# Attention P·V stage: four token tiles of a head pair grouped into one pass, with the transposed probabilities held until then

A Trainium2 kernel in Tile, reviewed for correctness before it was run.

## The reference

~~~python
import jax, jax.numpy as jnp
from jax import lax
import numpy as np
D_MODEL = 1024
BATCH = 1
SEQ = 512
DEPTH = 1
N_GROUPS_A = 8
GROUP_DIM_A = 64
WIDTH_A = N_GROUPS_A * GROUP_DIM_A
CHUNK = 128
N_HEADS_B = 8
HEAD_DIM_B = 64
WIDTH_B = N_HEADS_B * HEAD_DIM_B
MOBA_BLOCK = 256
MOBA_TOPK = 3
Q_BLOCK = 64
ROPE_THETA = 10000.0
D_FF = 2816
CONV_WIDTH = 3
DEEPNORM_ALPHA = (2.0 * DEPTH) ** 0.25
DEEPNORM_BETA = (8.0 * DEPTH) ** -0.25
LN_EPS = 1e-5
PROJ_WIDTH = 2 * WIDTH_A + 3 * WIDTH_B + 2 * D_MODEL
kernel_name = "hybrid_sgu_moba_convffn_deepnorm"
def layer_norm(x, g, b):
    xf = x.astype(jnp.float32)
    mu = jnp.mean(xf, axis=-1, keepdims=True)
    xc = xf - mu
    var = jnp.mean(jnp.square(xc), axis=-1, keepdims=True)
    y = xc * lax.rsqrt(var + LN_EPS) * g.astype(jnp.float32) + b.astype(jnp.float32)
    return y.astype(x.dtype)
def rope(x):
    s, dh = x.shape[1], x.shape[3]
    half = dh // 2
    inv_freq = ROPE_THETA ** (-jnp.arange(half, dtype=jnp.float32) / half)
    ang = jnp.arange(s, dtype=jnp.float32)[:, None] * inv_freq[None, :]
    cos = jnp.cos(ang)[None, :, None, :]
    sin = jnp.sin(ang)[None, :, None, :]
    xf = x.astype(jnp.float32)
    x1, x2 = xf[..., :half], xf[..., half:]
    out = jnp.concatenate([x1 * cos - x2 * sin, x2 * cos + x1 * sin], axis=-1)
    return out.astype(x.dtype)
def spatial_gating(u, v, ln_g, ln_b, w_s, b_s):
    bsz, s, _ = u.shape
    nc = s // CHUNK
    vn = layer_norm(v, ln_g, ln_b).reshape(bsz, nc, CHUNK, N_GROUPS_A, GROUP_DIM_A)
    w_causal = jnp.tril(w_s)
    mixed = jnp.einsum('gts,bcsgd->bctgd', w_causal, vn) + b_s.T[:, :, None]
    return u * mixed.reshape(bsz, s, WIDTH_A)
def moba_attention(q, k, v):
    bsz, s, h, dh = q.shape
    nb = -(-s // MOBA_BLOCK)
    pad = nb * MOBA_BLOCK - s
    qh = q.transpose(0, 2, 1, 3)
    kh = jnp.pad(k.transpose(0, 2, 1, 3), ((0, 0), (0, 0), (0, pad), (0, 0)))
    vh = jnp.pad(v.transpose(0, 2, 1, 3), ((0, 0), (0, 0), (0, pad), (0, 0)))
    k_blocks = kh.reshape(bsz, h, nb, MOBA_BLOCK, dh)
    v_blocks = vh.reshape(bsz, h, nb, MOBA_BLOCK, dh)
    k_mean = jnp.mean(k_blocks.astype(jnp.float32), axis=3)
    n_sel = min(MOBA_TOPK, nb)
    scale = dh ** -0.5
    b_idx = jnp.arange(bsz)[:, None, None, None]
    h_idx = jnp.arange(h)[None, :, None, None]
    def one_block(qb):
        q0 = qb * Q_BLOCK
        q_blk = lax.dynamic_slice_in_dim(qh, q0, Q_BLOCK, axis=2)
        own = q0 // MOBA_BLOCK
        q_pos = q0 + jnp.arange(Q_BLOCK)
        gate = jnp.einsum('bhqd,bhnd->bhqn', q_blk.astype(jnp.float32), k_mean)
        gate = jnp.where(jnp.arange(nb) < own, gate, -jnp.inf)
        _, idx = lax.top_k(gate, n_sel)
        sel_ok = jnp.arange(n_sel) < own
        k_sel = k_blocks[b_idx, h_idx, idx]
        v_sel = v_blocks[b_idx, h_idx, idx]
        s_sel = jnp.einsum('bhqd,bhqnkd->bhqnk', q_blk, k_sel).astype(jnp.float32) * scale
        s_sel = jnp.where(sel_ok[:, None], s_sel, -jnp.inf).reshape(bsz, h, Q_BLOCK, n_sel * MOBA_BLOCK)
        k_own = lax.dynamic_slice_in_dim(kh, own * MOBA_BLOCK, MOBA_BLOCK, axis=2)
        v_own = lax.dynamic_slice_in_dim(vh, own * MOBA_BLOCK, MOBA_BLOCK, axis=2)
        k_pos = own * MOBA_BLOCK + jnp.arange(MOBA_BLOCK)
        s_own = jnp.einsum('bhqd,bhkd->bhqk', q_blk, k_own).astype(jnp.float32) * scale
        s_own = jnp.where(k_pos[None, :] <= q_pos[:, None], s_own, -jnp.inf)
        p = jax.nn.softmax(jnp.concatenate([s_sel, s_own], axis=-1), axis=-1).astype(v.dtype)
        p_sel = p[..., :n_sel * MOBA_BLOCK].reshape(bsz, h, Q_BLOCK, n_sel, MOBA_BLOCK)
        p_own = p[..., n_sel * MOBA_BLOCK:]
        return (jnp.einsum('bhqnk,bhqnkd->bhqd', p_sel, v_sel)
                + jnp.einsum('bhqk,bhkd->bhqd', p_own, v_own))
    outs = lax.map(one_block, jnp.arange(s // Q_BLOCK))
    return outs.transpose(1, 0, 3, 2, 4).reshape(bsz, s, h * dh)
def token_mixer(x, w_in, b_gate, sgu_ln_g, sgu_ln_b, w_spatial, b_spatial,
                w_branch_a, w_branch_b, w_out):
    bsz, s, _ = x.shape
    proj = x @ w_in
    cuts = [WIDTH_A, 2 * WIDTH_A, 2 * WIDTH_A + WIDTH_B, 2 * WIDTH_A + 2 * WIDTH_B,
            2 * WIDTH_A + 3 * WIDTH_B, 2 * WIDTH_A + 3 * WIDTH_B + D_MODEL]
    u_a, v_a, q_b, k_b, v_b, g_a, g_b = jnp.split(proj, cuts, axis=-1)
    y_a = spatial_gating(jax.nn.gelu(u_a, approximate=False), jax.nn.gelu(v_a, approximate=False),
                         sgu_ln_g, sgu_ln_b, w_spatial, b_spatial)
    q_b = rope(q_b.reshape(bsz, s, N_HEADS_B, HEAD_DIM_B))
    k_b = rope(k_b.reshape(bsz, s, N_HEADS_B, HEAD_DIM_B))
    v_b = v_b.reshape(bsz, s, N_HEADS_B, HEAD_DIM_B)
    y_b = moba_attention(q_b, k_b, v_b)
    gate_a = jax.nn.sigmoid(g_a + b_gate[:D_MODEL])
    gate_b = jax.nn.sigmoid(g_b + b_gate[D_MODEL:])
    merged = gate_a * (y_a @ w_branch_a) + gate_b * (y_b @ w_branch_b)
    return merged @ w_out
def conv_ffn(x, w_up, conv_w, conv_b, w_down):
    h = x @ w_up
    c = h.shape[-1]
    h = lax.conv_general_dilated(h, conv_w[:, None, :], window_strides=(1,),
                                 padding=[(CONV_WIDTH - 1, 0)],
                                 dimension_numbers=('NWC', 'WIO', 'NWC'),
                                 feature_group_count=c) + conv_b
    a, g = jnp.split(h, 2, axis=-1)
    return (jax.nn.gelu(a, approximate=False) * g) @ w_down
def setup_inputs(seed: int = 0) -> dict:
    key = jax.random.key(seed)
    ks = jax.random.split(key, 20)
    f32 = jnp.float32
    nrm = lambda k, shape, sc: jax.random.normal(k, shape, f32) * sc
    L = DEPTH
    return {
        "x": nrm(ks[0], (BATCH, SEQ, D_MODEL), 1.0),
        "w_in": nrm(ks[1], (L, D_MODEL, PROJ_WIDTH), D_MODEL ** -0.5),
        "b_gate": nrm(ks[2], (L, 2 * D_MODEL), 0.01),
        "sgu_ln_g": 1.0 + nrm(ks[3], (L, WIDTH_A), 0.01),
        "sgu_ln_b": nrm(ks[4], (L, WIDTH_A), 0.01),
        "w_spatial": nrm(ks[5], (L, N_GROUPS_A, CHUNK, CHUNK), CHUNK ** -0.5),
        "b_spatial": 1.0 + nrm(ks[6], (L, N_GROUPS_A, CHUNK), 0.01),
        "w_branch_a": nrm(ks[7], (L, WIDTH_A, D_MODEL), WIDTH_A ** -0.5 * DEEPNORM_BETA),
        "w_branch_b": nrm(ks[8], (L, WIDTH_B, D_MODEL), WIDTH_B ** -0.5 * DEEPNORM_BETA),
        "w_out": nrm(ks[9], (L, D_MODEL, D_MODEL), D_MODEL ** -0.5 * DEEPNORM_BETA),
        "ln1_g": 1.0 + nrm(ks[10], (L, D_MODEL), 0.01),
        "ln1_b": nrm(ks[11], (L, D_MODEL), 0.01),
        "w_up": nrm(ks[12], (L, D_MODEL, 2 * D_FF), D_MODEL ** -0.5),
        "conv_w": nrm(ks[13], (L, CONV_WIDTH, 2 * D_FF), CONV_WIDTH ** -0.5),
        "conv_b": nrm(ks[14], (L, 2 * D_FF), 0.01),
        "w_down": nrm(ks[15], (L, D_FF, D_MODEL), D_FF ** -0.5 * DEEPNORM_BETA),
        "ln2_g": 1.0 + nrm(ks[16], (L, D_MODEL), 0.01),
        "ln2_b": nrm(ks[17], (L, D_MODEL), 0.01),
    }
def reference(x, w_in, b_gate, sgu_ln_g, sgu_ln_b, w_spatial, b_spatial, w_branch_a,
              w_branch_b, w_out, ln1_g, ln1_b, w_up, conv_w, conv_b, w_down, ln2_g, ln2_b):
    for l in range(DEPTH):
        mix = token_mixer(x, w_in[l], b_gate[l], sgu_ln_g[l], sgu_ln_b[l], w_spatial[l],
                          b_spatial[l], w_branch_a[l], w_branch_b[l], w_out[l])
        x = layer_norm(DEEPNORM_ALPHA * x + mix, ln1_g[l], ln1_b[l])
        ffn = conv_ffn(x, w_up[l], conv_w[l], conv_b[l], w_down[l])
        x = layer_norm(DEEPNORM_ALPHA * x + ffn, ln2_g[l], ln2_b[l])
    return x
_first_inputs = setup_inputs
def setup_inputs(seed=0):
    import zlib
    import numpy as np
    out = dict(_first_inputs(seed))
    spreads = {}
    factors = {'b_gate': 8.0,
     'sgu_ln_g': 8.0,
     'sgu_ln_b': 8.0,
     'b_spatial': 8.0,
     'ln1_g': 5.549,
     'ln1_b': 5.374,
     'conv_b': 8.0,
     'ln2_g': 5.712,
     'ln2_b': 5.744}
    for name, (base, spread) in spreads.items():
        noise = np.random.default_rng([zlib.crc32(name.encode()), seed]).standard_normal(out[name].shape)
        drawn = base * np.exp(spread * noise) if base else spread * noise
        out[name] = __import__('jax').numpy.asarray(drawn.astype(out[name].dtype))
    for name, factor in factors.items():
        out[name] = (out[name] * factor).astype(out[name].dtype)
    return out
_narrow_inputs = setup_inputs
def setup_inputs(seed=0):
    out = dict(_narrow_inputs(seed))
    wider = {'sgu_ln_g': 12.0,
     'sgu_ln_b': 12.0,
     'b_spatial': 8.0,
     'ln1_g': 4.87,
     'ln1_b': 4.82,
     'conv_b': 3.52,
     'ln2_g': 6.45,
     'ln2_b': 6.43}
    for name, times in wider.items():
        mean = out[name].mean()
        out[name] = (mean + times * (out[name] - mean)).astype(out[name].dtype)
    return out
_drawn_inputs = setup_inputs
def setup_inputs(seed=0):
    import zlib
    import numpy as np
    out = dict(_drawn_inputs(seed))
    spreads = {}
    factors = {}
    for name, (base, spread) in spreads.items():
        noise = np.random.default_rng([zlib.crc32(name.encode()), seed]).standard_normal(out[name].shape)
        drawn = base * np.exp(spread * noise) if base else spread * noise
        out[name] = __import__('jax').numpy.asarray(drawn.astype(out[name].dtype))
    for name, factor in factors.items():
        out[name] = (out[name] * factor).astype(out[name].dtype)
    return out
~~~

## The kernel before

This version passed the check below.

~~~python
from collections import deque
from contextlib import ExitStack
from functools import partial
import numpy as np
import concourse.bass as bass
import concourse.tile as tile
from concourse import mybir
from concourse._compat import with_exitstack
from concourse.masks import make_identity
F32 = mybir.dt.float32
F32R = mybir.dt.float32r
AF = mybir.ActivationFunctionType
ALU = mybir.AluOpType
AX = mybir.AxisListType
P = 128
S = 512
TT = S // P
D = 1024
KT = D // P
W = 512
NG = 8
NH = 8
HD = 64
HP = NH // 2
FF = 2816
NP = FF // P
ALPHA = float(2.0 ** 0.25)
EPS = 1e-5
THETA = 10000.0
CH = 1024
RAW_BUFS = 4
SPLIT_BUFS = 3
WAKE = 8
N_TOK = 5
C_GATE = 4 * N_TOK
C_BRANCH = C_GATE + 16
C_OUT = C_BRANCH + 8
C_UP = C_OUT + 8
C_DOWN = C_UP + 2 * NP
NQ = NP // 2
GROUPS = [(p, min(2, NQ - p)) for p in range(0, NQ, 2)]
TAIL = 3
NZ = 8
FIRST = [(w, g) for g in range(len(GROUPS))
         for w in (("B11", "Tq", "T3", "T2") if g < len(GROUPS) - 1 else ("T2", "B11", "T3", "Tq"))]
EARLY = {12: ("B21", 0), 16: ("B21", 1)}
LAST = [("B22", g) for g in range(TAIL, len(GROUPS))]
DOWN = []
for _n, _key in enumerate(FIRST):
    DOWN += [EARLY[_n], _key] if _n in EARLY else [_key]
DOWN += [("B21", g) for g in range(2, len(GROUPS))] + [("B22", g) for g in range(len(GROUPS))]
AT = {key: C_DOWN + i for i, key in enumerate(DOWN)}
N_CHUNKS = C_DOWN + len(DOWN)
PLAIN = {"B11": 0, "B12": 1, "B22": 2, "B21": 3}
SUMS = {"Tq": 0, "T3": 1, "T2": 2}
@with_exitstack
def decoder_layer(ctx: ExitStack, tc: tile.TileContext, wts, wd, xT, x, rope, wsp, par, sgu_gb, ln_gb, out):
    nc = tc.nc
    ctx.enter_context(tc.manual_schedule())
    const = ctx.enter_context(tc.tile_pool(name="const", bufs=1))
    big = ctx.enter_context(tc.tile_pool(name="big", bufs=18))
    ring = ctx.enter_context(tc.tile_pool(name="ring", bufs=SPLIT_BUFS))
    raws = ctx.enter_context(tc.tile_pool(name="raws", bufs=RAW_BUFS))
    t4 = ctx.enter_context(tc.tile_pool(name="t4", bufs=4))
    small = ctx.enter_context(tc.tile_pool(name="small", bufs=4))
    dram = ctx.enter_context(tc.tile_pool(name="dram", bufs=1, space=bass.MemoryType.DRAM))
    psum = ctx.enter_context(tc.tile_pool(name="psum", bufs=1, space=bass.MemoryType.PSUM))
    def unit(shape, dt, name):
        return big.tile(shape, dt, tag="u", name=name)
    def bank(i, name):
        return psum.tile([P, 512], F32, tag=f"bank{i}", name=name)
    def f32(ap):
        return ap.bitcast(F32)
    def split(hi, lo, src, sub=nc.vector):
        nc.scalar.activation(hi, src, AF.Copy)
        sub.tensor_sub(lo, src, f32(hi))
    fill = deque()
    def tick(n=1):
        for _ in range(min(n, len(fill))):
            fill.popleft()()
    def flush():
        tick(len(fill))
    prm = const.tile([P, 208], F32, name="prm")
    bg = prm[:, 0:16]
    bs = prm[:, 16:24]
    cw = prm[:, 24:24 + 132].rearrange("p (k f) -> p k f", k=3)
    cb = prm[:, 156:200]
    tabs = unit([P, 2, 4, 4, 64], F32, "tabs")
    sgb = tabs[:, 1].rearrange("p a b c -> p (a b c)")
    wt = unit([P, 2, NG, P], F32, "wt")
    raw, whl = {}, {}
    state = {"dma": 0, "split": 0}
    resident = set(range(C_OUT + 4, C_OUT + 8)) | {C_UP + 3} | {AT[key] for key in list(EARLY.values()) + LAST}
    with_chunk = {
        5: lambda: nc.sync.dma_start(tabs[:, 0], rope),
        8: lambda: nc.sync.dma_start(sgb, sgu_gb.partition_broadcast(P)),
        9: lambda: nc.sync.dma_start(wt[:, 0], wsp),
        10: lambda: nc.sync.dma_start(prm, par),
    }
    sums = dram.tile([3, P, NQ * 512], F32, name="sums")
    sum4 = dram.tile([2, P, NQ * 512], F32, name="sum4")
    fvs = dram.tile([NQ - NZ, P, 2, 3, 256], F32, name="fvs")
    x1s = dram.tile([2, P, 2 * D], F32, name="x1s")
    def source(i):
        if i < C_DOWN:
            return wts[i]
        w, g = DOWN[i - C_DOWN]
        p, n = GROUPS[g]
        at = wd[PLAIN[w]] if w in PLAIN else sums[SUMS[w]]
        return at[:, p * 512:(p + n) * 512]
    def issue(n):
        while state["dma"] < min(n, N_CHUNKS):
            i = state["dma"]
            raw[i] = raws.tile([P, CH], F32, tag="raw", name=f"raw{i}")
            if i == 0:
                for kk in range(2):
                    c = slice(kk * 512, (kk + 1) * 512)
                    nc.sync.dma_start(raw[i][:, c], wts[i][:, c])
            else:
                s = source(i)
                nc.sync.dma_start(raw[i][:, :s.shape[1]], s)
            if i in with_chunk:
                with_chunk[i]()
            state["dma"] += 1
    def split_to(n, sub=nc.vector):
        while state["split"] < min(n, N_CHUNKS):
            i = state["split"]
            issue(i + 1)
            if i in resident:
                t = unit([P, 2, CH], F32R, f"res{i}")
                h, l = t[:, 0], t[:, 1]
            else:
                h = ring.tile([P, CH], F32R, tag="wh", name=f"wh{i}")
                l = ring.tile([P, CH], F32R, tag="wl", name=f"wl{i}")
            n_c = source(i).shape[1]
            split(h[:, :n_c], l[:, :n_c], raw.pop(i)[:, :n_c], sub)
            whl[i] = (h, l)
            state["split"] += 1
            issue(i + 1 + RAW_BUFS)
    def chunk(i, ahead=3):
        split_to(i + ahead)
        return whl.pop(i)
    def mm3(ps, wh, wl, ah, al, w_moving, start, stop):
        if w_moving:
            nc.tensor.matmul(ps, ah, wh, start=start, stop=False)
            nc.tensor.matmul(ps, ah, wl, start=False, stop=False)
            nc.tensor.matmul(ps, al, wh, start=False, stop=stop)
        else:
            nc.tensor.matmul(ps, wh, ah, start=start, stop=False)
            nc.tensor.matmul(ps, wh, al, start=False, stop=False)
            nc.tensor.matmul(ps, wl, ah, start=False, stop=stop)
    def hl_tiles(name, n):
        ts = [unit([P, 2, 2, 512], F32R, f"{name}{i}") for i in range(n)]
        hi = lambda k: ts[k // 2][:, k % 2, 0]
        lo = lambda k: ts[k // 2][:, k % 2, 1]
        return ts, hi, lo
    ident = const.tile([P, P], F32, name="ident")
    make_identity(nc, ident)
    wake = bank(7, "wake")
    for i in range(WAKE):
        nc.tensor.matmul(wake[:, 0:P], ident, ident, start=True, stop=True)
    xs, xh, xl = hl_tiles("xT", KT // 2)
    xraw = [t4.tile([P, 2, 512], F32, tag="t4", name=f"xr{i}") for i in range(KT // 2)]
    nc.scalar.dma_start(xraw[0][:, 0], xT[:, 0])
    issue(1)
    nc.scalar.dma_start(xraw[0][:, 1], xT[:, 1])
    for i in range(1, KT // 2):
        nc.sync.dma_start(xraw[i], xT[:, 2 * i:2 * i + 2])
        issue(min(i + 1, RAW_BUFS))
    issue(RAW_BUFS)
    mask = const.tile([P, P], F32, name="mask")
    nc.gpsimd.memset(mask, 0.0)
    nc.gpsimd.affine_select(mask, mask, pattern=[[-1, P]], compare_op=ALU.is_ge, fill=-3.0e38,
                            base=0, channel_multiplier=1)
    mhalf = const.tile([P, TT], F32, name="mhalf")
    nc.gpsimd.memset(mhalf, -0.5)
    def first_splits():
        h = ring.tile([P, CH], F32R, tag="wh", name="wh0")
        l = ring.tile([P, CH], F32R, tag="wl", name="wl0")
        r = raw.pop(0)
        for kk in range(2):
            c = slice(kk * 512, (kk + 1) * 512)
            nc.scalar.activation(xh(kk), xraw[0][:, kk], AF.Copy)
            nc.vector.tensor_copy(h[:, c], r[:, c])
            nc.vector.tensor_sub(l[:, c], r[:, c], f32(h[:, c]))
            nc.vector.tensor_sub(xl(kk), xraw[0][:, kk], f32(xh(kk)))
        whl[0] = (h, l)
        state["split"] = 1
        issue(1 + RAW_BUFS)
    def proj_block(b, banks, hooks, done=None):
        for j in range(4):
            if b == 0:
                if j == 0:
                    first_splits()
                if j + 1 < 4:
                    split(xs[j + 1][:, :, 0], xs[j + 1][:, :, 1], xraw[j + 1])
            h, l = chunk(4 * b + j, 2 if b == 0 and j < 2 else 3)
            if j in hooks:
                hooks[j]()
            tok = lambda t: slice(t * P, (t + 1) * P)
            wc = lambda kk: slice(kk * 512, (kk + 1) * 512)
            if b == 0 and j == 0:
                for a, w in ((xh, h), (xh, l), (xl, h)):
                    for t in range(TT):
                        nc.tensor.matmul(banks[t], a(0)[:, tok(t)], w[:, wc(0)], start=(a is xh and w is h), stop=False)
            for i in range(2 * TT):
                kk, t = (i // TT, i % TT) if j < 3 else (i % 2, i // 2)
                k = 2 * j + kk
                if b == 0 and k == 0:
                    continue
                mm3(banks[t], h[:, wc(kk)], l[:, wc(kk)], xh(k)[:, tok(t)], xl(k)[:, tok(t)], True,
                    k == 0, k == KT - 1)
                tick()
                if k == KT - 1 and done:
                    done(t)
        flush()
    def whole(banks):
        return [((ps, 0, 512),) for ps in banks]
    def banks_of(name, ids):
        return [bank(i, f"{name}{t}") for t, i in enumerate(ids)]
    def rope_tile(ps, t, which, r, m):
        cosT, sinT = tabs[:, 0, 2 * which, t], tabs[:, 0, 2 * which + 1, t]
        pv, rv, mv = (z.rearrange("p (h d) -> p h d", h=NH) for z in (ps, r[:, t], m[:, t]))
        nc.vector.tensor_mul(mv[:, :, 0:32], pv[:, :, 32:64], sinT[:, None, 0:32].to_broadcast([P, NH, 32]))
        nc.vector.tensor_mul(mv[:, :, 32:64], pv[:, :, 0:32], sinT[:, None, 32:64].to_broadcast([P, NH, 32]))
        nc.vector.tensor_mul(rv, pv, cosT[:, None, :].to_broadcast([P, NH, HD]))
        nc.gpsimd.tensor_add(r[:, t], r[:, t], m[:, t])
    halves = ((slice(0, 64), slice(64, 128)), (slice(64, 128), slice(0, 64)))
    qs, kd, kl = [], [], []
    def put_q(z, tok):
        for (own, other), d in zip(halves, qs):
            nc.scalar.activation(d[own, :, tok], z[own], AF.Copy)
            nc.vector.tensor_sub(d[other, :, tok], z[own], f32(d[own, :, tok]))
    def put_k(z, tok):
        for (own, other), d, e in zip(halves, kd, kl):
            nc.scalar.activation(d[own, :, tok], z[own], AF.Copy)
            nc.vector.tensor_sub(e[own, :, tok], z[own], f32(d[own, :, tok]))
            nc.scalar.activation(d[other, :, tok], f32(d[own, :, tok]), AF.Copy)
            nc.vector.tensor_copy(e[other, :, tok], f32(e[own, :, tok]))
    def head_transpose(r, t, b, name, put):
        rv = r[:, t].rearrange("p (a k) -> p a k", a=HP)
        got = {}
        def one(hp):
            if hp == 0:
                got["ps"] = bank(b, name).rearrange("p (a k) -> p a k", a=HP)
            nc.tensor.transpose(got["ps"][:, hp], rv[:, hp], ident)
            if hp == HP - 1:
                nc.scalar.activation(rv, got["ps"], AF.Copy)
                put(rv, slice(t * P, (t + 1) * P))
        return [partial(one, hp) for hp in range(HP)]
    def rope_hooks(src, which, name, put, ids):
        r = unit([P, TT, 512], F32, f"{name}r")
        def ropes():
            m = unit([P, TT, 512], F32, f"{name}m")
            for t in range(TT):
                rope_tile(src[t], t, which, r, m)
        def transposes(ts):
            for t in ts:
                fill.extend(head_transpose(r, t, ids[t], f"{name}t{t}", put))
        return {0: ropes, 1: lambda: transposes((0, 1)), 2: lambda: transposes((2, 3))}
    units = [(hp, t) for hp in range(HP) for t in range(TT)]
    live, Y = {}, {}
    def qk(n, b0):
        hp, t = units[n]
        N = (t + 1) * P
        sc = [bank(b0 + s, f"s{n}_{s}") for s in range(2)]
        nm = small.tile([P, 2], F32, tag="nm", name=f"nm{n}")
        sm = small.tile([P, 2], F32, tag="sm", name=f"sm{n}")
        pr = t4.tile([P, 2, 512], F32, tag="t4", name=f"p{n}")
        def one():
            for s in range(2):
                q = qs[s][:, hp, t * P:(t + 1) * P]
                nc.tensor.matmul(sc[s][:, :N], q, kd[s][:, hp, :N], start=True, stop=False)
                nc.tensor.matmul(sc[s][:, :N], q, kl[s][:, hp, :N], start=False, stop=True)
            for s in range(2):
                nc.vector.tensor_add(sc[s][:, N - P:N], sc[s][:, N - P:N], mask)
                nc.vector.tensor_reduce(nm[:, s:s + 1], sc[s][:, :N], axis=AX.X, op=ALU.max, negate=True)
                nc.scalar.activation(pr[:, s, :N], sc[s][:, :N], AF.Exp, bias=nm[:, s:s + 1], accum_out=sm[:, s:s + 1])
            rc = small.tile([P, 2], F32, tag="rc", name=f"rc{n}")
            nc.vector.reciprocal(rc, sm)
            for s in range(2):
                nc.vector.tensor_scalar(pr[:, s, :N], pr[:, s, :N], rc[:, s:s + 1], None, op0=ALU.mult)
            live[n] = pr
        return [one]
    def pt(n, b0):
        hp, t = units[n]
        N = (t + 1) * P
        def one():
            ps, pr = [bank(b0 + s, f"tp{n}_{s}") for s in range(2)], live[n]
            tr = t4.tile([P, 2, 512], F32, tag="t4", name=f"pt{n}")
            for s in range(2):
                for k in range(t + 1):
                    c = slice(k * P, (k + 1) * P)
                    nc.tensor.transpose(ps[s][:, c], pr[:, s, c], ident)
                nc.scalar.activation(tr[:, s, :N], ps[s][:, :N], AF.Copy)
            live[n] = tr
        return [one]
    def av(n):
        hp, t = units[n]
        def one():
            if t == 0:
                Y[hp] = bank(2 + hp % 2, f"Y{hp}")
            tr = live.pop(n)
            for k in range(t + 1):
                for s in range(2):
                    nc.tensor.matmul(Y[hp][s * 64:s * 64 + 64, t * P:(t + 1) * P],
                                     v[:, k, (2 * hp + s) * 64:(2 * hp + s) * 64 + 64], tr[:, s, k * P:(k + 1) * P],
                                     start=(k == 0), stop=(k == t))
            if t == TT - 1:
                split(ybh(hp), ybl(hp), Y.pop(hp))
        return [one]
    kb = banks_of("k", (0, 1, 2, 3))
    proj_block(0, kb, {})
    kl.extend(unit([P, HP, S], F32R, f"kl{s}") for s in range(2))
    kd.extend(unit([P, HP, S], F32R, f"kd{s}") for s in range(2))
    qb = banks_of("q", (4, 5, 6, 7))
    proj_block(1, qb, rope_hooks(kb, 1, "k", put_k, (0, 1, 2, 3)))
    nc.gpsimd.affine_select(wt[:, 1], wt[:, 0], pattern=[[0, NG], [1, P]], compare_op=ALU.is_ge, fill=0.0,
                            base=0, channel_multiplier=-1)
    qs.extend(unit([P, HP, S], F32R, f"qs{s}") for s in range(2))
    va = banks_of("va", (0, 1, 2, 3))
    proj_block(2, va, rope_hooks(qb, 0, "q", put_q, (4, 5, 6, 7)))
    vg = unit([P, TT, W], F32, "vg")
    def v_norm():
        mv = small.tile([P, TT, 2], F32, tag="mv", name="mvA")
        rs = small.tile([P, TT], F32, tag="rs", name="rsA")
        for t in range(TT):
            nc.scalar.activation(vg[:, t], va[t], AF.Gelu)
            st = small.tile([P, 6], F32, tag="st", name=f"stA{t}")
            nc.vector.bn_stats(st, vg[:, t])
            nc.vector.bn_aggr(mv[:, t], st)
        nc.vector.tensor_scalar(rs, mv[:, :, 1], EPS, None, op0=ALU.add)
        nc.gpsimd.tensor_tensor(rs, rs, mhalf, op=ALU.pow)
        for t in range(TT):
            nc.vector.scalar_tensor_tensor(vg[:, t], vg[:, t], mv[:, t, 0:1], sgb[:, 0:W],
                                           op0=ALU.subtract, op1=ALU.mult)
            nc.vector.scalar_tensor_tensor(vg[:, t], vg[:, t], rs[:, t:t + 1], sgb[:, W:2 * W],
                                           op0=ALU.mult, op1=ALU.add)
    ua = banks_of("ua", (4, 5, 6, 7))
    proj_block(3, ua, {0: v_norm, 2: lambda: fill.extend(qk(0, 0)),
                       3: lambda: fill.extend([lambda: None] * 2 + pt(0, 2) + qk(1, 0))})
    u = unit([P, TT, W], F32, "u")
    ya, yah, yal = hl_tiles("yA", 2)
    def u_gelu():
        for t in range(TT):
            nc.scalar.activation(u[:, t], ua[t], AF.Gelu)
    def mix(i):
        ps = bank(4 + i, f"sg{i}")
        for a in range(2):
            g = 2 * i + a
            o = ps[:, a * 256:(a + 1) * 256].rearrange("p (c d) -> p c d", c=TT)
            nc.tensor.matmul(o, wt[:, 1, g], vg[:, :, g * 64:(g + 1) * 64], start=True, stop=True)
        for a in range(2):
            g = 2 * i + a
            o = ps[:, a * 256:(a + 1) * 256].rearrange("p (c d) -> p c d", c=TT)
            uu = u[:, :, g * 64:(g + 1) * 64]
            nc.vector.scalar_tensor_tensor(uu, o, bs[:, g:g + 1], uu, op0=ALU.add, op1=ALU.mult)
    yt = {}
    def ya_transpose(k, half):
        if half == 0:
            yt[k] = bank((4, 5, 6, 7)[k], f"yt{k}")
        for t in (2 * half, 2 * half + 1):
            nc.tensor.transpose(yt[k][:, t * P:(t + 1) * P], u[:, t, k * P:(k + 1) * P], ident)
        if half == 1:
            split(yah(k), yal(k), yt.pop(k))
    vb = banks_of("vb", (2, 3, 0, 1))
    v = unit([P, TT, W], F32, "v")
    def v_copy(t):
        if t < 2:
            nc.vector.tensor_copy(v[:, t], vb[t])
        else:
            nc.scalar.activation(v[:, t], vb[t], AF.Copy)
    proj_block(4, vb, {0: u_gelu, 1: lambda: fill.extend(partial(mix, i) for i in range(4)),
                       2: lambda: fill.extend(partial(ya_transpose, i // 2, i % 2) for i in range(8))}, v_copy)
    gt, yb = [], {}
    def yb_at(k, i):
        if k // 2 not in yb:
            yb[k // 2] = unit([P, 2, 2, 512], F32R, f"yB{k // 2}")
        return yb[k // 2][:, k % 2, i]
    ybh, ybl = (lambda k: yb_at(k, 0)), (lambda k: yb_at(k, 1))
    for n in range(16):
        h, l = chunk(C_GATE + n)
        ps = bank(n % 2, f"g{n}")
        slots = [[] for _ in range(KT)]
        if n < 13:
            slots[0] += qk(n + 2, 4)
        if n == 12:
            slots[6] += qk(15, 4)
        if n + 1 < 16:
            slots[3] += pt(n + 1, 6)
        slots[3] += av(n)
        for k in range(KT):
            mm3(ps, h[:, k * P:(k + 1) * P], l[:, k * P:(k + 1) * P], xh(k), xl(k), False, k == 0, k == KT - 1)
            for f in slots[k]:
                f()
        if n % 4 == 0:
            gt.append(unit([P, 4, 512], F32, f"gt{n // 4}"))
        nc.scalar.activation(gt[n // 4][:, n % 4], ps, AF.Identity, bias=bg[:, n:n + 1])
    xres = unit([P, 2, D], F32, "x01"), unit([P, 2, D], F32, "x23")
    def xt(t):
        return xres[t // 2][:, t % 2]
    lnp = unit([P, 2, D], F32, "lnp")
    mt, mh, ml = hl_tiles("m", KT // 2)
    for f in range(KT):
        h, l = chunk(C_BRANCH + f)
        ga, gb = gt[f // 4][:, f % 4], gt[2 + f // 4][:, f % 4]
        nc.scalar.activation(ga, ga, AF.Sigmoid)
        nc.scalar.activation(gb, gb, AF.Sigmoid)
        pa, pb = bank(4 + 2 * (f % 2), f"ba{f}"), bank(5 + 2 * (f % 2), f"bb{f}")
        for k in range(4):
            mm3(pa, h[:, k * P:(k + 1) * P], l[:, k * P:(k + 1) * P], yah(k), yal(k), False, k == 0, k == 3)
        for k in range(4):
            c = slice((4 + k) * P, (5 + k) * P)
            mm3(pb, h[:, c], l[:, c], ybh(k), ybl(k), False, k == 0, k == 3)
        nc.vector.tensor_mul(ga, pa, ga)
        nc.vector.tensor_mul(gb, pb, gb)
        nc.vector.tensor_add(ga, ga, gb)
        split(mh(f), ml(f), ga)
        if f == 2:
            for i in range(2):
                nc.gpsimd.dma_start(xres[i], x[:, 2 * i:2 * i + 2])
            nc.gpsimd.dma_start(lnp.rearrange("p a d -> p (a d)"), ln_gb[0].partition_broadcast(P))
    def tok_half(first, n_k, banks, ah, al, stop=True):
        for j in range(n_k // 2):
            h, l = chunk(first + j)
            for i in range(2 * TT):
                kk, t = (i // TT, i % TT) if 2 * j + 2 < n_k else (i % 2, i // 2)
                k = 2 * j + kk
                tok = slice(t * P, (t + 1) * P)
                for ps, lo, hi in banks[t]:
                    c = slice(kk * 512 + lo, kk * 512 + hi)
                    mm3(ps, h[:, c], l[:, c], ah(k)[:, tok], al(k)[:, tok], True, k == 0, stop and k == n_k - 1)
                tick()
    def residual(t, ps, lo, hi):
        nc.vector.scalar_tensor_tensor(xt(t)[:, lo:hi], xt(t)[:, lo:hi], ALPHA, ps, op0=ALU.mult, op1=ALU.add)
    def stats(t, st, i, lo, hi):
        nc.vector.bn_stats(st[:, i], xt(t)[:, lo:hi])
    def norm(t, st, i, quick):
        mv = small.tile([P, 2], F32, tag="mvl", name=f"mv{i}{t}")
        rs = small.tile([P, 1], F32, tag="rsl", name=f"rs{i}{t}")
        nc.vector.bn_aggr(mv, st.rearrange("p a b -> p (a b)"))
        nc.vector.tensor_scalar(rs, mv[:, 1:2], EPS, None, op0=ALU.add)
        nc.gpsimd.tensor_tensor(rs, rs, mhalf[:, 0:1], op=ALU.pow)
        halves = slice(0, 512), slice(512, 1024)
        for c in halves:
            nc.vector.scalar_tensor_tensor(xt(t)[:, c], xt(t)[:, c], mv[:, 0:1], lnp[:, 0, c],
                                           op0=ALU.subtract, op1=ALU.mult)
        for c in halves:
            if quick:
                nc.vector.scalar_tensor_tensor(xt(t)[:, c], xt(t)[:, c], rs, lnp[:, 1, c], op0=ALU.mult, op1=ALU.add)
            else:
                nc.scalar.activation(xt(t)[:, c], xt(t)[:, c], AF.Copy, scale=rs)
                nc.gpsimd.tensor_add(xt(t)[:, c], xt(t)[:, c], lnp[:, 1, c])
    b0 = banks_of("o0", (0, 1, 2, 3))
    tok_half(C_OUT, KT, whole(b0), mh, ml)
    split_to(C_OUT + 8)
    split_to(C_UP + 3, nc.gpsimd)
    sts = [small.tile([P, 2, 6], F32, tag="sts", name=f"st1{t}") for t in range(TT)]
    for t in range(TT):
        residual(t, b0[t], 0, 512)
        stats(t, sts[t], 0, 0, 512)
    res = [whl.pop(C_OUT + 4 + j) for j in range(4)]
    x1, x1h, x1l = hl_tiles("x1T", KT // 2)
    def x1_transpose(t):
        tok = slice(t * P, (t + 1) * P)
        got = {}
        def one(k):
            if k % 4 == 0:
                got["ps"] = bank(2 * (t % 2) + k // 4, f"xt{t}_{k // 4}").rearrange("p (b k) -> p b k", b=4)
            nc.tensor.transpose(got["ps"][:, k % 4], xt(t)[:, k * P:(k + 1) * P], ident)
            if k % 4 == 3:
                for i in (k // 2 - 1, k // 2):
                    b = 2 * (i % 2)
                    split(x1[i][:, :, 0, tok], x1[i][:, :, 1, tok], got["ps"][:, b:b + 2])
        fill.extend(partial(one, k) for k in range(KT))
    for t in range(TT):
        tok = slice(t * P, (t + 1) * P)
        ps = bank(4 + t, f"o1{t}")
        if t >= 2:
            x1_transpose(t - 2)
        for k in range(KT):
            h, l = res[k // 2]
            c = slice((k % 2) * 512, (k % 2) * 512 + 512)
            mm3(ps, h[:, c], l[:, c], mh(k)[:, tok], ml(k)[:, tok], True, k == 0, k == KT - 1)
            tick(2)
        flush()
        residual(t, ps, 512, 1024)
        stats(t, sts[t], 1, 512, 1024)
        norm(t, sts[t], 0, t >= 2)
    fu, fz, held = {}, [], {}
    def conv_ffn_tail(n, ps):
        p, odd = n // 2, n % 2
        ac = t4.tile([P, 2, 512], F32, tag="t4", name=f"cv{n}")
        fs = [s * NP + p + odd * NQ for s in range(2)]
        for s, f in enumerate(fs):
            nc.scalar.activation(ac[:, s], ps[s], AF.Identity, bias=cb[:, f:f + 1], scale=cw[:, 2, f:f + 1])
        for s, f in enumerate(fs):
            for tap, sh in ((1, 1), (0, 2)):
                nc.vector.scalar_tensor_tensor(ac[:, s, sh:], ps[s][:, :S - sh], cw[:, tap, f:f + 1], ac[:, s, sh:],
                                               op0=ALU.mult, op1=ALU.add)
        nc.scalar.activation(ac[:, 0], ac[:, 0], AF.Gelu)
        if not odd:
            held[p] = t4.tile([P, 4, 256], F32, tag="t4", name=f"sa{p}")
            nc.vector.tensor_mul(held[p][:, 2:4].rearrange("p a b -> p (a b)"), ac[:, 0], ac[:, 1])
            return
        if p < NZ:
            if p % 4 == 0:
                fz.append(unit([P, 4, 2, 256], F32, f"fz{p // 4}"))
            z = fz[p // 4][:, p % 4]
        else:
            z = ac[:, 1].rearrange("p (a b) -> p a b", a=2)
        sa = held.pop(p)
        def combine():
            nc.vector.tensor_mul(z.rearrange("p a b -> p (a b)"), ac[:, 0], ac[:, 1])
            nc.vector.tensor_sub(sa[:, 0], z[:, 0], sa[:, 2])
            nc.vector.tensor_add(sa[:, 1], sa[:, 3], sa[:, 0])
            nc.vector.tensor_sub(sa[:, 2], sa[:, 3], sa[:, 2])
            fu[p] = unit([P, 2, 4, 256], F32R, f"fu{p}")
            split(fu[p][:, 0], fu[p][:, 1], sa)
            if p >= NZ:
                return second
            return lambda: None
        def second():
            if p >= NZ:
                s4 = ac[:, 0, 0:256]
                nc.vector.tensor_sub(s4, sa[:, 1], z[:, 1])
                v2 = unit([P, 2, 3, 256], F32R, f"fvp{p}")
                split(v2[:, 0, 0:2], v2[:, 1, 0:2], z)
                split(v2[:, 0, 2], v2[:, 1, 2], s4)
                nc.sync.dma_start(fvs[p - NZ], f32(v2))
        if p == NQ - 1:
            return combine
        combine()()
    def up_banks(n):
        b = (4, 6, 0, 2)[n % 4]
        return [bank(b + s, f"up{n}_{s}") for s in range(2)]
    def up_part(ps, h, l, lo, hi):
        for k in range(KT):
            c = slice(k * P, (k + 1) * P)
            mm3(ps[:, lo:hi], h[:, c], l[:, c], x1h(k)[:, lo:hi], x1l(k)[:, lo:hi], False, k == 0, k == KT - 1)
            tick()
    stage = {}
    stage_at = {n: p for p, n in enumerate([2, 4] + list(range(3, 20, 2)))}
    stage_at = dict(zip(sorted(stage_at), range(NQ)))
    cols = lambda p: slice(p * 512, (p + 1) * 512)
    def stage_load(p):
        stage[p] = unit([P, 4, 512], F32, f"st{p}")
        nc.sync.dma_start(stage[p], wd[:, :, cols(p)].rearrange("a p c -> p a c"))
    def stage_add(p):
        s = stage[p]
        nc.vector.tensor_add(s[:, 0], s[:, 0], s[:, 1])
        nc.vector.tensor_add(s[:, 1], s[:, 1], s[:, 2])
        nc.vector.tensor_add(s[:, 2], s[:, 0], s[:, 2])
        nc.vector.tensor_add(s[:, 3], s[:, 2], s[:, 3])
    def stage_split(p):
        th = t4.tile([P, 2, 512], F32R, tag="t4", name=f"th{p}")
        split(th[:, 0], th[:, 1], stage[p][:, 3])
        stage[p] = stage[p], th
    def stage_store(p):
        s, th = stage.pop(p)
        nc.sync.dma_start(sums[:, :, cols(p)].rearrange("a p c -> p a c"), s[:, 0:3])
        nc.sync.dma_start(sum4[:, :, cols(p)].rearrange("a p c -> p a c"), f32(th))
    split_to(C_UP + 4, nc.gpsimd)
    first = [whl.pop(C_UP + i) for i in range(4)]
    up01 = [up_banks(0), up_banks(1)]
    for part in range(2):
        for j in range(2):
            for s in range(2):
                if part == 0 and s == 1 - j:
                    x1_transpose(2 + j)
                up_part(up01[j][s], *first[2 * j + s], part * 256, part * 256 + 256)
            flush()
            if part == 1 and j == 0:
                split_to(C_UP + 6)
                stage_load(0)
                conv_ffn_tail(0, up01[0])
    prev = up01[1]
    for n in range(2, NP):
        ps = up_banks(n)
        for s in range(2):
            up_part(ps[s], *chunk(C_UP + 2 * n + s), 0, S)
            if s == 0:
                if n - 2 in stage_at:
                    stage_store(stage_at[n - 2])
                if n == 3:
                    for i in range(2):
                        nc.sync.dma_start(x1s[i], xres[i].rearrange("p a d -> p (a d)"))
                if n + 1 in stage_at:
                    stage_load(stage_at[n + 1])
                conv_ffn_tail(n - 1, prev)
                if n - 1 in stage_at:
                    stage_split(stage_at[n - 1])
                if n in stage_at:
                    stage_add(stage_at[n])
        prev = ps
    split_to(C_DOWN + 3)
    combine_last = conv_ffn_tail(NP - 1, prev)
    acc = {"B11": banks_of("c1", (0, 1)), "Tq": banks_of("c5", (2, 3)), "T3": banks_of("c7", (4, 5)),
           "T2": banks_of("c6", (6, 7))}
    left = {"Tq": 0, "T2": 1, "T3": 2, "B11": 3}
    fvz, fvs4 = {}, {}
    def second_places(p):
        if p % 2 == 0:
            fvz[p // 2] = unit([P, 2, 2, 2, 256], F32R, f"fvz{p // 2}")
        if p % 4 == 0:
            fvs4[p // 4] = unit([P, 4, 2, 256], F32R, f"fvs{p // 4}")
        return fvz[p // 2][:, p % 2], fvs4[p // 4][:, p % 4]
    def second_operands(p):
        vz, vs = second_places(p)
        z = fz[p // 4][:, p % 4]
        s4 = t4.tile([P, 256], F32, tag="t4", name=f"s4_{p}")
        nc.vector.tensor_sub(s4, f32(fu[p][:, 0, 1]), z[:, 1])
        nc.vector.tensor_add(s4, f32(fu[p][:, 1, 1]), s4)
        split(vz[:, 0], vz[:, 1], z)
        split(vs[:, 0], vs[:, 1], s4)
    def load_fv(p):
        vz, vs = second_places(p)
        nc.gpsimd.dma_start(f32(vz), fvs[p - NZ, :, :, 0:2])
        nc.gpsimd.dma_start(f32(vs), fvs[p - NZ, :, :, 2])
    def second_half(w, p, hl, i):
        tok = slice(i * P, (i + 1) * P)
        if w == "B22":
            return fvs4[p // 4][:, p % 4, hl, tok]
        return fvz[p // 2][:, p % 2, hl, 1 if w == "B21" else 0, tok]
    def prod(ps, hl, kk, a, start, stop, lo=0, hi=512):
        c = slice(kk * 512 + lo, kk * 512 + hi)
        mm3(ps, hl[0][:, c], hl[1][:, c], a[0], a[1], True, start, stop)
    ring_order = [key for key in DOWN if AT[key] not in resident]
    def take(key):
        split_to(AT[key] + 1)
        n = ring_order.index(key)
        if n + 1 < len(ring_order):
            split_to(AT[ring_order[min(n + 2, len(ring_order) - 1)]] + 1)
        return whl.pop(AT[key])
    t4w = {}
    def load_t4(g):
        p0, np_ = GROUPS[g]
        if g < TAIL:
            t = unit([P, 2, CH], F32R, f"t4w{g}")
            t4w[g] = t[:, 0], t[:, 1]
        else:
            t4w[g] = [ring.tile([P, CH], F32R, tag=tag, name=f"t4{tag}{g}") for tag in ("wh", "wl")]
        for i in range(2):
            nc.gpsimd.dma_start(f32(t4w[g][i][:, :np_ * 512]), sum4[i, :, p0 * 512:(p0 + np_) * 512])
    cA, cB = slice(0, 512), slice(512, 1024)
    kept = {}
    def leave(w):
        if w == "B11":
            for i in range(2):
                nc.vector.tensor_sub(kept["T2"][:, i], kept["T2"][:, i], acc["B11"][i])
            for i in range(2):
                residual(2 + i, acc["B11"][i], 0, 512)
            return
        kept[w] = t4.tile([P, 2, 512], F32, tag="t4", name=f"kept{w}")
        for i in range(2):
            nc.scalar.activation(kept[w][:, i], acc[w][i], AF.Copy)
    seconds = (6, 8, 10, 12, 14, 16, 18, 19)
    for n, (w, g) in enumerate(FIRST):
        hl = take((w, g))
        if n == 3:
            combine_rest = combine_last()
        if n == 5:
            combine_rest()
        p0, np_ = GROUPS[g]
        for kk in range(np_):
            for i in range(2):
                a = [fu[p0 + kk][:, x, left[w], i * P:(i + 1) * P] for x in range(2)]
                prod(acc[w][i], hl, kk, a, p0 + kk == 0, p0 + kk == NQ - 1)
        if n in seconds:
            second_operands(seconds.index(n))
        if g == len(GROUPS) - 1:
            leave(w)
        if n == 15:
            xres = [None, unit([P, 2, D], F32, "x23b")]
            nc.gpsimd.dma_start(xres[1].rearrange("p a d -> p (a d)"), x1s[1])
        if n == 17:
            xres[0] = unit([P, 2, D], F32, "x01b")
            nc.gpsimd.dma_start(xres[0].rearrange("p a d -> p (a d)"), x1s[0])
        if n in (19, 20, 21):
            load_fv(NZ + n - 19)
    sts = [small.tile([P, 4, 6], F32, tag="sts2", name=f"st2{t}") for t in range(TT)]
    def stat(t, lo, hi):
        for i in range(lo // 256, hi // 256):
            stats(t, sts[t], i, 256 * i, 256 * i + 256)
    def first_half(i):
        residual(2 + i, kept["T2"][:, i], 512, 1024)
        nc.vector.tensor_sub(xt(2 + i)[:, cB], xt(2 + i)[:, cB], kept["Tq"][:, i])
    def other_half(i):
        uu, c7, c5 = (kept[w][:, i] for w in ("T2", "T3", "Tq"))
        nc.vector.tensor_sub(uu, uu, c7)
        nc.vector.scalar_tensor_tensor(xt(i)[:, cA], xt(i)[:, cA], ALPHA, uu, op0=ALU.mult, op1=ALU.subtract)
        nc.vector.tensor_sub(uu, uu, c5)
        residual(i, uu, 512, 1024)
        stat(i, 512, 1024)
    def second(w, g, hl, banks, tiles, first, last, lo=0, hi=512):
        p0, np_ = GROUPS[g]
        for kk in range(np_):
            p = p0 + kk
            for i in tiles:
                prod(banks[i], hl, kk, [second_half(w, p, x, i) for x in range(2)], p == first, p == last, lo, hi)
    def finish(t):
        norm(t, sts[t], 1, True)
        nc.sync.dma_start(out[t * P:(t + 1) * P, :], xt(t))
    G = len(GROUPS)
    head = range(TAIL)
    tail = range(TAIL, G)
    ps = banks_of("c2", (6, 7))
    for g in range(G):
        hl = take(("B21", g)) if g > 1 else whl.pop(AT["B21", g])
        second("B21", g, hl, ps, (0, 1), 0, NQ - 1)
        if g == 0:
            first_half(0)
            first_half(1)
            lnp = unit([P, 2, D], F32, "lnp2")
            nc.gpsimd.dma_start(lnp.rearrange("p a d -> p (a d)"), ln_gb[1].partition_broadcast(P))
        if g in (1, 2):
            other_half(g - 1)
            load_t4(g - 1)
    for i in range(2):
        nc.vector.tensor_add(xt(2 + i)[:, cA], xt(2 + i)[:, cA], ps[i])
        stat(2 + i, 0, 512)
    ps = banks_of("c3", (0, 1))
    for g in head:
        second("B22", g, take(("B22", g)), ps, (0, 1), 0, NQ - 1)
        split_to(AT["B22", TAIL + g] + 1)
        if g == 0:
            load_t4(2)
        load_t4(TAIL + g)
    res = [whl.pop(AT["B22", g]) for g in tail]
    for i in range(2):
        for g in tail:
            second("B22", g, res[g - TAIL], ps, (i,), 0, NQ - 1)
        nc.vector.tensor_sub(xt(2 + i)[:, cB], xt(2 + i)[:, cB], ps[i])
        stat(2 + i, 512, 1024)
        finish(2 + i)
    ps = banks_of("c4", (2, 3))
    for g in range(G):
        second("T4", g, t4w[g], ps, (0,), 0, NQ - 1)
    nc.vector.tensor_add(xt(0)[:, cA], xt(0)[:, cA], ps[0])
    stat(0, 0, 512)
    finish(0)
    for g in head:
        second("T4", g, t4w[g], ps, (1,), 0, 2 * TAIL - 1)
    nc.vector.tensor_add(xt(1)[:, cA], xt(1)[:, cA], ps[1])
    for a in range(2):
        lo, hi = 256 * a, 256 * a + 256
        pz = bank(4 + a, f"c4{a}")[:, 0:256]
        for g in tail:
            second("T4", g, t4w[g], {1: pz}, (1,), 2 * TAIL, NQ - 1, lo, hi)
        nc.vector.tensor_add(xt(1)[:, lo:hi], xt(1)[:, lo:hi], pz)
        stat(1, lo, hi)
    t = 1
    mv = small.tile([P, 2], F32, tag="mvl", name="mvz")
    rs = small.tile([P, 1], F32, tag="rsl", name="rsz")
    nc.vector.bn_aggr(mv, sts[t].rearrange("p a b -> p (a b)"))
    nc.vector.tensor_scalar(rs, mv[:, 1:2], EPS, None, op0=ALU.add)
    nc.gpsimd.tensor_tensor(rs, rs, mhalf[:, 0:1], op=ALU.pow)
    z = xt(t)
    parts = (slice(0, 512), nc.sync), (slice(512, D), nc.scalar)
    for c, _ in parts:
        nc.vector.scalar_tensor_tensor(z[:, c], z[:, c], mv[:, 0:1], lnp[:, 0, c], op0=ALU.subtract, op1=ALU.mult)
    for c, queue in parts:
        nc.vector.scalar_tensor_tensor(z[:, c], z[:, c], rs, lnp[:, 1, c], op0=ALU.mult, op1=ALU.add)
        queue.dma_start(out[t * P:(t + 1) * P, c], z[:, c])
def _rows(w, cols):
    K, n = w.shape
    return np.ascontiguousarray(w.reshape(K // P, P, n // cols, cols).transpose(2, 1, 0, 3))
def _tok_chunks(w):
    r = _rows(w, 512)
    nb, _, kt, _ = r.shape
    return r.reshape(nb, P, kt // 2, 2, 512).transpose(0, 2, 1, 3, 4).reshape(-1, P, CH)
def _feat_chunks(w):
    return _rows(w, P).reshape(-1, P, w.shape[0])
def _rope_tables():
    half = HD // 2
    inv = np.float32(THETA) ** (-np.arange(half, dtype=np.float32) / np.float32(half))
    ang = np.arange(S, dtype=np.float32)[:, None] * inv[None, :].astype(np.float32)
    cos, sin = np.cos(ang), np.sin(ang)
    cc = np.concatenate([cos, cos], 1)
    ss = np.concatenate([-sin, sin], 1)
    sc = np.float32(HD ** -0.5)
    t = np.stack([cc * sc, ss * sc, cc, ss]).astype(np.float32)
    return np.ascontiguousarray(t.reshape(4, TT, P, HD).transpose(2, 0, 1, 3))
def kernel(**inputs):
    import concourse.bacc as bacc
    from concourse.bass_utils import run_bass_kernel_spmd
    a = {k: np.asarray(v) for k, v in inputs.items()}
    w_in = a["w_in"][0]
    cuts = np.cumsum([0, W, W, W, W, W, D, D])
    uA, vA, qB, kB, vB, gA, gB = (w_in[:, cuts[i]:cuts[i + 1]] for i in range(7))
    up = a["w_up"][0]
    up = _feat_chunks(up).reshape(2, 2, NQ, P, CH).transpose(2, 1, 0, 3, 4).reshape(-1, P, CH)
    br = np.concatenate([_feat_chunks(a["w_branch_a"][0]), _feat_chunks(a["w_branch_b"][0])], axis=2)
    wts = np.concatenate([_tok_chunks(kB), _tok_chunks(qB), _tok_chunks(vA), _tok_chunks(uA), _tok_chunks(vB),
                          _feat_chunks(gA), _feat_chunks(gB), br, _tok_chunks(a["w_out"][0]), up])
    dn = a["w_down"][0].reshape(2, NQ, P, 2, 512).transpose(0, 3, 2, 1, 4).reshape(2, 2, P, NQ * 512)
    wd = np.stack([dn[0, 0], dn[0, 1], dn[1, 1], dn[1, 0]])
    x = a["x"][0]
    col = lambda v: v.reshape(-1, P).T
    par = np.concatenate([col(a["b_gate"][0]), a["b_spatial"][0].T,
                          *(col(a["conv_w"][0, k]) for k in range(3)), col(a["conv_b"][0]),
                          np.zeros((P, 8), np.float32)], axis=1)
    feeds = {
        "wts": wts,
        "wd": wd,
        "xT": x.T.reshape(KT, P, S).transpose(1, 0, 2),
        "x": x.reshape(TT, P, D).transpose(1, 0, 2),
        "rope": _rope_tables(),
        "wsp": a["w_spatial"][0].transpose(2, 0, 1),
        "par": par,
        "sgu_gb": np.concatenate([a["sgu_ln_g"][0], a["sgu_ln_b"][0]]),
        "ln_gb": np.stack([np.concatenate([a["ln1_g"][0], a["ln1_b"][0]]),
                           np.concatenate([a["ln2_g"][0], a["ln2_b"][0]])]),
    }
    feeds = {k: np.ascontiguousarray(v) for k, v in feeds.items()}
    nc = bacc.Bacc("TRN2", target_bir_lowering=False, num_devices=1)
    aps = [nc.dram_tensor(k, v.shape, mybir.dt.from_np(v.dtype), kind="ExternalInput").ap() for k, v in feeds.items()]
    o = nc.dram_tensor("y", (S, D), F32, kind="ExternalOutput").ap()
    with tile.TileContext(nc) as tc:
        decoder_layer(tc, *aps, o)
    r = run_bass_kernel_spmd(nc, [feeds], core_ids=[0])
    return r.results[0]["y"].reshape(1, S, D)
~~~

## The change

The P·V products of a head pair are no longer issued one token tile at a time across four gate chunks. They are issued together once all four transposed probability tiles exist, so the PSUM accumulator is held only for that short pass. To hold the tiles that long, the middle ones are packed into one 8 KiB `big` slot per head pair (`rows`), and the others stay in `t4`. The last head pair starts its packed slot one tile later, and `av` now runs ahead of the next `pt`.

~~~diff
--- before.py
+++ after.py
@@ -258,9 +258,9 @@
             for t in ts:
                 fill.extend(head_transpose(r, t, ids[t], f"{name}t{t}", put))
         return {0: ropes, 1: lambda: transposes((0, 1)), 2: lambda: transposes((2, 3))}
     units = [(hp, t) for hp in range(HP) for t in range(TT)]
-    live, Y = {}, {}
+    live, rows = {}, {}
     def qk(n, b0):
         hp, t = units[n]
         N = (t + 1) * P
         sc = [bank(b0 + s, f"s{n}_{s}") for s in range(2)]
@@ -285,30 +285,36 @@
     def pt(n, b0):
         hp, t = units[n]
         N = (t + 1) * P
         def one():
-            ps, pr = [bank(b0 + s, f"tp{n}_{s}") for s in range(2)], live[n]
-            tr = t4.tile([P, 2, 512], F32, tag="t4", name=f"pt{n}")
+            ps, pr = [bank(b0 + s, f"tp{n}_{s}") for s in range(2)], live.pop(n)
+            first = 2 if hp == HP - 1 else 1
+            if t == first:
+                rows[hp] = unit([P, 2048], F32, f"pt{hp}")
+            if first <= t < TT - 1:
+                o = t * (t + 1) * P
+                tr = rows[hp][:, o:o + 2 * N].rearrange("p (a b) -> p a b", a=2)
+            else:
+                tr = t4.tile([P, 2, 512], F32, tag="t4", name=f"pt{n}")
             for s in range(2):
                 for k in range(t + 1):
                     c = slice(k * P, (k + 1) * P)
                     nc.tensor.transpose(ps[s][:, c], pr[:, s, c], ident)
                 nc.scalar.activation(tr[:, s, :N], ps[s][:, :N], AF.Copy)
             live[n] = tr
         return [one]
-    def av(n):
-        hp, t = units[n]
+    def av(hp):
         def one():
-            if t == 0:
-                Y[hp] = bank(2 + hp % 2, f"Y{hp}")
-            tr = live.pop(n)
-            for k in range(t + 1):
-                for s in range(2):
-                    nc.tensor.matmul(Y[hp][s * 64:s * 64 + 64, t * P:(t + 1) * P],
-                                     v[:, k, (2 * hp + s) * 64:(2 * hp + s) * 64 + 64], tr[:, s, k * P:(k + 1) * P],
-                                     start=(k == 0), stop=(k == t))
-            if t == TT - 1:
-                split(ybh(hp), ybl(hp), Y.pop(hp))
+            y = bank(2 + hp % 2, f"Y{hp}")
+            for t in range(TT):
+                tr = live.pop(hp * TT + t)
+                for k in range(t + 1):
+                    for s in range(2):
+                        nc.tensor.matmul(y[s * 64:s * 64 + 64, t * P:(t + 1) * P],
+                                         v[:, k, (2 * hp + s) * 64:(2 * hp + s) * 64 + 64], tr[:, s, k * P:(k + 1) * P],
+                                         start=(k == 0), stop=(k == t))
+            rows.pop(hp)
+            split(ybh(hp), ybl(hp), y)
         return [one]
     kb = banks_of("k", (0, 1, 2, 3))
     proj_block(0, kb, {})
     kl.extend(unit([P, HP, S], F32R, f"kl{s}") for s in range(2))
@@ -385,11 +391,12 @@
         if n < 13:
             slots[0] += qk(n + 2, 4)
         if n == 12:
             slots[6] += qk(15, 4)
+        if n % TT == TT - 1:
+            slots[3] += av(n // TT)
         if n + 1 < 16:
             slots[3] += pt(n + 1, 6)
-        slots[3] += av(n)
         for k in range(KT):
             mm3(ps, h[:, k * P:(k + 1) * P], l[:, k * P:(k + 1) * P], xh(k), xl(k), False, k == 0, k == KT - 1)
             for f in slots[k]:
                 f()
~~~

## The check

The check is the build for the chip, then a run in the instruction-level simulator with its race detector on. The run must end, and the outputs must be finite and agree with the reference within bounds. The ways it can end:

A. it passes
B. a data race: two accesses to the same memory (SBUF, PSUM or DRAM) that nothing orders, a PSUM bank conflict among them
C. a semaphore race: a wait that different increments can meet, or an increment or clear that is not ordered with a wait and can change what the wait sees
D. deadlock or hang: instructions wait on each other for ever, whether the build finds the cycle, the simulator stops, or the run times out
E. NaN or inf turns up in an output or on the way
F. wrong values: finite, but they differ from the reference by more than the check allows
G. a read of memory that was never written or still holds another tile's data, or an access out of bounds
H. the build refuses the kernel: no space, an operand or instruction that the hardware rules do not allow, or a check of the builder such as low-precision accumulation
I. the chip stops the program with an error

## The review, before the run

**t4 slots (4).** Tiles now live longer, so this was traced trip by trip.
- Entering n=0 the live set is {pt0, p1}.
- n=0: `qk(2)` adds p2, and `pt(1)` writes into `rows`, which frees p1.
- n=1: p3 arrives and p2 goes.
- n=2: p4 arrives, then `pt(3)` takes a t4 tile. That makes {pt0, p3, p4, pt3}, four, before p3 goes.
- n=3: p5 makes four again. `slots[3] += av(n // TT)` comes before `pt(n+1)`, so pt0 and pt3 are gone before pt4 is written. The exit set is {pt4, p5}, the same shape as at entry.
- The last pair differs. At n=12, `pt(13)` goes to t4: {p13, pt12, p14, pt13}, four. p13 is released, and `qk(15)` in `slots[6]` makes four.
- n=13: p14 goes into `rows[3]`. n=14: {pt12, pt13, p15, pt15}, four.

The count never reaches five. Every wait is on earlier program order.

**big slots (18).** This is the place that deserves the least trust.
- Through the middle of the gate loop the live units are xT 4, `kl`/`kd`/`qs` 6, `v` 1 and `ya` 2, which is 13. `gt`, `yB` and `rows` come on top.
- By then `tabs`, `wt`, `vg`, `u` and the rope tiles have had their last access.
- After n=8: 13 + 3 gt + yB0 + `rows[2]` = 18, exactly full.
- At n=11 `yB1` is first written by `split(ybh(hp), ybl(hp), y)`. The last read of `rows[2]` is the t=2 matmul group, earlier in the same `av`. The slot is free by then and the total stays at 18.
- At n=12 the pool is full until `qk(15)` drops the six q/k units. `first = 2 if hp == HP - 1 else 1` keeps `pt(13)` out of `rows`.
- `gt[3]` and `rows[3]` both come after that release, giving 13 and then 14.

Lists such as `kl` and `xs` keep Python references to the end, and the earlier version still fitted. Slots therefore go back by last access, not by reference count.

**Packing in `rows`.** `o = t * (t + 1) * P`: t=1 covers 256..768 and t=2 covers 768..1536. Both lie inside 2048 and are disjoint. The view has inner length N. Both `s` halves are written to `:N` before any read, and the unwritten 0..256 is never read. A [P, 2048] F32 tile is 8 KiB, no larger than the other units.

**PSUM.** Gate uses banks 0/1, `qk` 4/5, `pt` 6/7 and `y` 2/3, so nothing is shared. `vb` in banks 2/3 was evacuated by `v_copy`. Within `y`, s=0 and s=1 lie on different quadrants. For each t the group runs from `start=(k == 0)` to `stop=(k == t)` before the next t starts. The Trainium skill's PSUM page says a starting matmul clears only written-bits over the bank and the quadrants written, so finished columns keep their data. The matmul order within a head pair is unchanged. The next user of the same bank comes two head pairs later, after `split`.

**Order of production.** `av(hp)` at n=4hp+3 needs live[4hp..4hp+3]. The last is set by `pt(4hp+3)` at n=4hp+2, including `pt(15)` at n=14. `live.pop(n)` in `pt` is always preceded by that unit's `qk`.

**Names.** A `rows` unit and a t4 tile can both be called `pt0`. The passing version already repeats names (`st10`, `c40`), so this is harmless. `Y` has no remaining user, and `first` is local to its closure.

**Semaphores.** All waits are generated, and none are written by hand. The `rows` writes (ScalarE) and reads (TensorE) are ordinary tile accesses.

**Numerics.** Operands, dtypes and summation order per output are identical to before.

Later phases see the same tiles, because `rows[3]` ends at n=15 before `x01` or `lnp` is written.

Chances: A 93%, B 1%, C 0.5%, D 2.5%, E 0.5%, F 1%, G 0.5%, H 1%, I 0%.
Forecast: A.

## The result

The version passed the check. It also gave the right result on a Trainium2 chip.

## An earlier try

An earlier version of this change deadlocked:

~~~text
DeadlockException: Deadlock detected!
Tile raw38_1855 (needed by I-1856, InstDMACopy from kernel.py::121) is waiting for a slot of tag 'raw' of pool 'raws' (bufs=4); all of that tag's slots are held by raw34_1588, raw35_1648, raw36_1709, raw37_1773.
Tile yB1_1835 (needed by I-1836, InstActivation from kernel.py::75) is waiting for a slot of tag 'u' of pool 'big' (bufs=18); all of that tag's slots are held by gt0_1109, gt1_1376, gt2_1642, kd0_283, kd1_284, kl0_281, kl1_282, pt3_1809, qs0_485, qs1_486, v_874, xT0_101, xT1_102, xT2_103, xT3_104, yA0_868, yA1_869, yB0_1302.
Tile s15_0_1863 (needed by I-1911, InstMatmult from kernel.py::273) is waiting for a slot of tag 'bank4' of pool 'psum' (bufs=1); all of that tag's slots are held by s14_0_1858.
If the tiles on a line above must be live at the same time, raise bufs= for their tag or give some of them another tag.
  line 825, in kernel: with tile.TileContext(nc) as tc:
~~~

From that version to this one:

~~~diff
--- before.py
+++ after.py
@@ -287,9 +287,10 @@
         N = (t + 1) * P
         def one():
             ps, pr = [bank(b0 + s, f"tp{n}_{s}") for s in range(2)], live.pop(n)
-            if t == 0:
+            first = 2 if hp == HP - 1 else 1
+            if t == first:
                 rows[hp] = unit([P, 2048], F32, f"pt{hp}")
-            if t < TT - 1:
+            if first <= t < TT - 1:
                 o = t * (t + 1) * P
                 tr = rows[hp][:, o:o + 2 * N].rearrange("p (a b) -> p a b", a=2)
             else:
@@ -391,10 +392,10 @@
             slots[0] += qk(n + 2, 4)
         if n == 12:
             slots[6] += qk(15, 4)
+        if n % TT == TT - 1:
+            slots[3] += av(n // TT)
         if n + 1 < 16:
             slots[3] += pt(n + 1, 6)
-        if n % TT == TT - 1:
-            slots[3] += av(n // TT)
         for k in range(KT):
             mm3(ps, h[:, k * P:(k + 1) * P], l[:, k * P:(k + 1) * P], xh(k), xl(k), False, k == 0, k == KT - 1)
             for f in slots[k]:
~~~

## Why

The riskiest resource is the `big` pool, 18 slots of tag "u". Through the middle of the gate loop, 13 units stay live: `xT` 4, `kl`/`kd`/`qs` 6, `v` 1 and `yA` 2. After n=8 come `gt0` to `gt2`, `yB0` and `rows[2]`, which makes 18.

At n=11 this version runs `slots[3] += av(n // TT)` before `pt(n+1)`. The last read of `rows[2]` is the t=2 matmul group of `av(2)`. `split(ybh(hp), ybl(hp), y)` follows, so `yB1` takes the slot of `rows[2]` and the pool stays at 18. `first = 2 if hp == HP - 1 else 1` sends `pt(12)` and `pt(13)` to t4. `rows[3]` is first written by `pt(14)` at n=13, after `qk(15)` in `slots[6]` of n=12 has read `qs`, `kd` and `kl` for the last time.

The earlier try shows the slip. There `pt(12)` opened `rows[3]` at t == 0 and came before `av(2)`, both in n=11. In code order `pt3_1809` (in this pool, `rows[3]`) comes first, then `yB1_1835`, then, in n=12, `raw38_1855`, `s14_0_1858` and `s15_0_1863`. `rows[3]` got the slot that `rows[2]` left, and `yB1` found 18 holders.

The six q/k units among them are released only by `qk(15)`. Its matmul waits for bank4, held by `s14_0_1858`. That bank needs the `Exp` of `qk(14)`, which stands behind the `yB1` activation on ScalarE. The Trainium skill's PSUM page calls that engine's queue strict FIFO. Under `tc.manual_schedule()`, which keeps each engine's instructions in the order written, the `Exp` cannot be taken first, and this closes the cycle.

The raw line is a consequence. At n=12, `chunk(32)` splits raw34 and asks for raw38, and that split also stands behind the `yB1` write on ScalarE.

The t4 pool has 4 slots and peaks at four, for example with {pt0, p3, p4, pt3} at n=2, {pt0, p4, p5, pt3} at n=3, and {pt12, p14, pt13, p15} after `qk(15)` at n=12. With `av` first, pt0 and pt3 are gone before `pt4` is written.

Inside `rows`, `o = t * (t + 1) * P` gives 256..768 and 768..1536, which are disjoint and lie within 2048. Using `t * P` as the offset would overlap them and give wrong values (not run).

In PSUM, `y` in bank 2 or 3 meets no other user in the loop. Each t finishes its k chain before the next starts, and the two s halves are on different quadrants. A `start` therefore clears no sum that is still being added to.

The try and this version differ in two edits, and neither was run alone. By count, the reorder alone would still ask for `rows[3]` at n=11, a nineteenth unit, with `qk(14)`'s `Exp` behind it. The other edit also moves the t=0 tile of every pair to t4; alone it would fit `big`. In t4 the copies of `pt(4)`, `pt(8)` and `pt(12)` would then rely on p4, p8 and p12 being released by their transposes first. Whether `first = 1` for the last pair would hang or only delay is not settled either.

## On a chip

The run on a Trainium2 chip gave the right result, so for these inputs the simulator pass left no fault open that showed in the values. Neither result shown tells whether the kernel became faster.

## The review in hindsight

The forecast was right, and the deciding step was the `big` count: "After n=8: 13 + 3 gt + yB0 + `rows[2]` = 18, exactly full", followed by the order of release and first write at n=11. It also named this pool as the place that deserves the least trust.

The list in the earlier try bears the count out. It names exactly the same 17 units plus one packed tile, there `pt3_1809`. It also supports the statement that slots go back by last access: `tabs`, `wt`, `vg` and `u` are still named in Python, yet are absent from the holders.

The review further saw that `first = 2 if hp == HP - 1 else 1` keeps `pt(13)` out of `rows` while the pool is full, and that `gt[3]` and `rows[3]` come after `qk(15)`. The t4 trace holds trip by trip. No real flaw was found.

## What to carry to other kernels

When a change holds tiles longer or packs several into one slot, count every live tile of the tag at each first write, trip by trip, and treat the last group separately. At a full pool, find the instruction whose last read frees a slot, and check that nothing it needs stands behind the waiting write on an in-order engine. Consuming the old group before producing the first tile of the next one can lower the peak. A slot wait can show up elsewhere as well, as full load buffers or a held PSUM bank.
